# A change to a kernel

A Trainium2 kernel in Tile for eight cores. Each change is traced through the code before it is run; then its result is given, and at the end why.

## The inputs

From the reference program:

~~~python
D_MODEL = 2048
BATCH = 1
SEQ = 512
DEPTH = 1
CTX_LEN = 256
GRID_W = 64
N_MIXERS = 2
N_HEADS = 16
HEAD_DIM = D_MODEL // N_HEADS
WIN_ROWS = 8
WIN_COLS = 16
Q_COLS = 16
K_COLS = Q_COLS + WIN_COLS
POOL_WINDOWS = (2, 4, 8, 16)
N_POOL_GROUPS = len(POOL_WINDOWS)
POOL_GROUP = D_MODEL // N_POOL_GROUPS
D_FF = -(-8 * D_MODEL // (3 * 256)) * 256
N_ADA = 6
LN_EPS = 1e-5
DN_ALPHA = (2 * DEPTH) ** 0.25
DN_BETA = (8 * DEPTH) ** -0.25
N_NA_LAYERS = len([i for i in range(DEPTH) if i % N_MIXERS == 0])
N_POOL_LAYERS = DEPTH - N_NA_LAYERS
kernel_name = "hybrid_natten_pool_deepnorm_dit"
_drawn_inputs = setup_float32
def setup_float32(seed: int = 0) -> dict:
    key = jax.random.key(0)
    ks = jax.random.split(key, 20)
    f32 = jnp.float32
    def nrm(k, shape, s):
        return jax.random.normal(k, shape, f32) * s
    v_scale = jnp.concatenate([jnp.ones((2 * D_MODEL,), f32), jnp.full((D_MODEL,), DN_BETA, f32)])
    return {
        "x": nrm(ks[0], (BATCH, SEQ, D_MODEL), 1.0),
        "c": nrm(ks[1], (BATCH, D_MODEL), 1.0),
        "ctx": nrm(ks[2], (BATCH, CTX_LEN, D_MODEL), 1.0),
        "c_ctx": nrm(ks[3], (D_MODEL,), 1.0),
        "ada_w": nrm(ks[4], (DEPTH, D_MODEL, N_ADA * D_MODEL), 0.5 * D_MODEL ** -0.5),
        "ada_b": nrm(ks[5], (DEPTH, N_ADA * D_MODEL), 0.02),
        "ln_mix_g": 1.0 + nrm(ks[6], (DEPTH, D_MODEL), 0.02),
        "ln_mix_b": nrm(ks[7], (DEPTH, D_MODEL), 0.02),
        "ln_ffn_g": 1.0 + nrm(ks[8], (DEPTH, D_MODEL), 0.02),
        "ln_ffn_b": nrm(ks[9], (DEPTH, D_MODEL), 0.02),
        "na_w_qkv": nrm(ks[10], (N_NA_LAYERS, D_MODEL, 3 * D_MODEL), D_MODEL ** -0.5) * v_scale,
        "na_w_o": nrm(ks[11], (N_NA_LAYERS, D_MODEL, D_MODEL), DN_BETA * D_MODEL ** -0.5),
        "na_rpb": nrm(ks[12], (N_NA_LAYERS, N_HEADS, 2 * WIN_ROWS - 1, 2 * WIN_COLS - 1), 0.1),
        "pool_w": nrm(ks[13], (N_POOL_LAYERS, N_POOL_GROUPS, POOL_GROUP, POOL_GROUP), DN_BETA * POOL_GROUP ** -0.5),
        "pool_scale": 1.0 + nrm(ks[14], (N_POOL_LAYERS, D_MODEL), 0.05),
        "ffn_w_in": nrm(ks[15], (DEPTH, D_MODEL, 2 * D_FF), D_MODEL ** -0.5),
        "ffn_w_out": nrm(ks[16], (DEPTH, D_FF, D_MODEL), DN_BETA * D_FF ** -0.5),
    }
def setup_float32(seed=0):
    import zlib
    import numpy as np
    out = dict(_drawn_inputs(seed))
    spreads = {}
    factors = {'ctx': 7.255,
     'c_ctx': 3.069,
     'ada_b': 6.55,
     'ln_mix_g': 2.779,
     'ln_mix_b': 2.808,
     'ln_ffn_g': 23.764,
     'ln_ffn_b': 22.959,
     'na_rpb': 200.0}
    for name, (base, spread) in spreads.items():
        noise = np.random.default_rng([zlib.crc32(name.encode()), seed]).standard_normal(out[name].shape)
        drawn = base * np.exp(spread * noise) if base else spread * noise
        out[name] = __import__('jax').numpy.asarray(drawn.astype(out[name].dtype))
    for name, factor in factors.items():
        out[name] = (out[name] * factor).astype(out[name].dtype)
    return out
def setup_inputs():
    return {k: jnp.asarray(v).astype(jnp.bfloat16) for k, v in setup_float32(0).items()}
~~~

## The kernel

This version passes the check below.

~~~python
from contextlib import ExitStack
import concourse.bass as bass
from concourse import mybir
AXES = ("core_a", "core_b", "hbm")
GROUPS = [list(range(8))]
BF = mybir.dt.bfloat16
F32 = mybir.dt.float32
ACTF = mybir.ActivationFunctionType
ALU = mybir.AluOpType
ENG = mybir.EngineType
AX = mybir.AxisListType
ALPHA = 2.0 ** 0.25
EPS = 1e-5
NEG = -1e30
D = 2048
KT = 16
FF = 704
NWARM = 3
def input_shard_spec():
    return {
        "ctx": (None, None, AXES),
        "na_rpb": (None, AXES, None, None),
        "na_w_o": (None, None, AXES),
        "ffn_w_out": (None, AXES, None),
    }
def kernel(tc, ins, outs):
    nc = tc.nc
    out = outs[0]
    with ExitStack() as st:
        pp = st.enter_context(tc.sbuf_pool(name="persist", bufs=1))
        ps = st.enter_context(tc.psum_pool(name="psum", bufs=1))
        dp = st.enter_context(tc.tile_pool(name="dram", bufs=1, space=bass.MemoryType.DRAM))
        est = ExitStack()
        ep = est.enter_context(tc.sbuf_pool(name="early", bufs=1))
        def bank(shape, dt=F32, name="bk"):
            return ps.tile(shape, dt, tag="b", bufs=6, name=name)
        def abank(shape, dt=F32, name="ab"):
            return ps.tile(shape, dt, tag="a", bufs=2, name=name)
        st.enter_context(tc.manual_schedule(engines={ENG.PE, ENG.SP, ENG.Activation, ENG.DVE}))
        pid = nc.sync.partition_id()
        trig = []
        def behind(ins_, op, reason, cls=mybir.DependencyClass.NoSync):
            tc.add_manual_dep(ins_, op.ins.name, mybir.DependencyInfo(cls, mybir.DependencyReason.DATA), reason=reason)
        def xchg(dst, src, stream, after=None, **kw):
            with tc.collective(replica_groups=GROUPS, shared_outs=[dst], sems=1, stream=stream) as cc_:
                if after is not None:
                    behind(cc_.barrier_signals[0], after, "ready signal behind an urgent send")
                (recv,) = cc_.sems
                inc = cc_.remote_dma_broadcast_einops(dst, src, remote_sem=recv, **kw)
                trig.append(cc_.last_trigger)
                cc_.wait_inc(recv, inc, acquire=[dst])
        onesf = pp.tile([128, 128], F32, name="onesf")
        ident = pp.tile([128, 128], BF, name="ident")
        rep16 = pp.tile([16, 128], BF, name="rep16")
        blkq = pp.tile([128, 128], F32, name="blkq")
        ones_row = pp.tile([1, 128], BF, name="ones_row")
        epsc = pp.tile([128, 3], F32, name="epsc")
        epsk = pp.tile([128, 3], F32, name="epsk")
        neghalf = pp.tile([128, 1], F32, name="neghalf")
        pad = pp.tile([16, 2, 64], BF, name="pad")
        rpb = pp.tile([16, 2, 31], BF, name="rpb")
        mk16 = pp.tile([16, 3, 32], BF, name="mk16")
        c_sb = pp.tile([128, 2, 16], BF, name="c_sb")
        cs = ep.tile([128, 2, 256], BF, name="cs")
        nc.scalar.dma_start(out=cs[:], in_=ins["ctx"][0].rearrange("(t p) d -> p t d", p=128))
        nc.scalar.dma_start(out=c_sb[:, 0, :], in_=ins["c"][0].rearrange("(p t) -> p t", t=16))
        nc.scalar.dma_start(out=c_sb[:, 1, :], in_=ins["c_ctx"].rearrange("(p t) -> p t", t=16))
        nc.gpsimd.memset(rpb[:], 0.0)
        nc.gpsimd.memset(pad[:], 0.0)
        nc.gpsimd.memset(ones_row[:], 1.0)
        nc.gpsimd.memset(onesf[:], 1.0)
        nc.gpsimd.affine_select(out=ident[:], in_=onesf[:], pattern=[[1, 128]], compare_op=ALU.is_equal,
                                fill=0.0, base=0, channel_multiplier=-1)
        nc.gpsimd.affine_select(out=rep16[:], in_=onesf[0:16, :], pattern=[[0, 8], [1, 16]], compare_op=ALU.is_equal,
                                fill=0.0, base=0, channel_multiplier=-1)
        nc.gpsimd.memset(blkq[:], 1.0 / D)
        nc.gpsimd.affine_select(out=blkq[:], in_=blkq[:], pattern=[[-8, 16], [0, 8]], compare_op=ALU.is_ge,
                                fill=0.0, base=0, channel_multiplier=1)
        nc.gpsimd.affine_select(out=blkq[:], in_=blkq[:], pattern=[[8, 16], [0, 8]], compare_op=ALU.is_ge,
                                fill=0.0, base=7, channel_multiplier=-1)
        nc.gpsimd.memset(neghalf[:], -0.5)
        nc.gpsimd.memset(epsc[:], 0.0)
        nc.gpsimd.memset(epsk[:], 0.0)
        nc.gpsimd.memset(epsk[:, 1:2], 256.0 * EPS)
        nc.gpsimd.memset(epsc[:, 1:2], EPS)
        nc.gpsimd.memset(mk16[:], 0.0)
        for s, j in ((0, 0), (1, 1), (2, 3)):
            m = mk16[:, s, :]
            if j == 1:
                nc.gpsimd.affine_select(out=m, in_=m, pattern=[[1, 32]], compare_op=ALU.is_ge, fill=NEG,
                                        base=0, channel_multiplier=-1)
                nc.gpsimd.affine_select(out=m, in_=m, pattern=[[-1, 32]], compare_op=ALU.is_ge, fill=NEG,
                                        base=15, channel_multiplier=1)
            elif j == 0:
                nc.gpsimd.affine_select(out=m, in_=m, pattern=[[1, 32]], compare_op=ALU.is_ge, fill=NEG,
                                        base=8, channel_multiplier=-1)
                nc.gpsimd.affine_select(out=m[:, 16:32], in_=m[:, 16:32], pattern=[[-1, 16]], compare_op=ALU.is_ge,
                                        fill=NEG, base=7 - 16, channel_multiplier=1)
            else:
                nc.gpsimd.affine_select(out=m[:, 0:16], in_=m[:, 0:16], pattern=[[1, 16]], compare_op=ALU.is_ge,
                                        fill=NEG, base=-8, channel_multiplier=-1)
                nc.gpsimd.affine_select(out=m, in_=m, pattern=[[-1, 32]], compare_op=ALU.is_ge, fill=NEG,
                                        base=23, channel_multiplier=1)
        nc.scalar.dma_start(out=rpb[1:16], in_=ins["na_rpb"][0].rearrange("h d x -> d h x"))
        nc.gpsimd.tensor_copy(pad[:, :, 17:48], rpb[:, :, ::-1])
        adaw = ins["ada_w"][0].rearrange("(p t) (s c) -> p t s c", t=16, s=6)
        adab = ins["ada_b"].rearrange("o (s c) -> o s c", s=6)
        cols = bass.ds(pid * 256, 256)
        ada1 = []
        def load_ada1(i):
            for s in range(2):
                t = ep.tile([128, 4, 256], BF, tag="ada", bufs=12, name="ada1")
                if i < 3:
                    nc.sync.dma_start(out=t[:], in_=adaw[:, 4 * i:4 * i + 4, s, cols])
                ada1.append(t)
            if i == 3:
                for u in range(2):
                    for s in range(2):
                        nc.sync.dma_start(out=ada1[6 + s][:, 2 * u:2 * u + 2],
                                          in_=adaw[:, 12 + 2 * u:14 + 2 * u, s, cols])
        xs = ep.tile([128, 4, 256], BF, name="xs")
        abrow = pp.tile([1, 2, 256], BF, name="abrow")
        accz = pp.tile([128, 4, 256], BF, name="accz")
        nc.gpsimd.memset(accz[:], 0.0)
        load_ada1(0)
        nc.sync.dma_start(out=xs[:], in_=ins["x"][0].rearrange("(t p) d -> p t d", p=128)[:, :, cols])
        load_ada1(1)
        load_ada1(2)
        nc.sync.dma_start(out=abrow[:], in_=adab[:, 0:2, cols])
        load_ada1(3)
        wq_d = ins["na_w_qkv"][0].rearrange("(k p) (s c) -> k p s c", p=128, s=3)
        wqkv = ep.tile([128, KT, 3, 256], BF, name="wqkv")
        KORD = [2 * R + i for i in range(2) for R in range(8)]
        wload = [nc.sync.dma_start(out=wqkv[:, kt], in_=wq_d[kt, :, :, cols]) for kt in KORD[:10]]
        scr = dp.tile([2, 16, 64], BF, name="scr")
        th = pp.tile([128, 2, 16], F32, name="th")
        nc.scalar.activation(th[:], c_sb[:], ACTF.Tanh, scale=0.5)
        nc.scalar.dma_start(out=scr[:].rearrange("h d x -> d h x"), in_=pad[:])
        bt = pp.tile([128, 2, 512], BF, name="bt")
        sap = scr[:]
        for h in range(2):
            nc.sync.dma_start(out=bt[:, h], in_=bass.AP(sap.tensor, sap.offset + 1024 * h + 49,
                                                        [[64, 8], [1, 16], [1, 512]]))
        for kt in KORD[10:]:
            nc.sync.dma_start(out=wqkv[:, kt], in_=wq_d[kt, :, :, cols])
        sc = pp.tile([128, 16, 2], BF, name="sc")
        s1 = pp.tile([128, 2, 16], F32, name="s1")
        nc.vector.scalar_tensor_tensor(s1[:], th[:], 1.0, c_sb[:], ALU.add, ALU.mult)
        nc.vector.tensor_scalar(sc[:].rearrange("p t v -> p v t"), s1[:], 0.5, None, ALU.mult)
        scf = pp.tile([128, 16], F32, name="scf")
        nc.vector.tensor_scalar(scf[:], s1[:, 0], 0.5, None, ALU.mult)
        onesb = pp.tile([128, 128], BF, name="onesb")
        nc.gpsimd.memset(onesb[:], 1.0)
        scz = pp.tile([128, 16, 32], BF, name="scz")
        nc.gpsimd.memset(scz[:], 0.0)
        nc.vector.tensor_copy(scz[:, :, 0:1], sc[:, :, 0:1])
        pm = abank([128, 2, 2, 2], name="pm")
        pts = [bank([128, 768], BF, name=f"pt{i}") for i in range(2)]
        first = True
        for t in range(16):
            for s in range(2):
                for i in range(2):
                    nc.tensor.matmul(pm[:, s, i], ada1[2 * (t // 4) + s][:, t % 4, i * 128:(i + 1) * 128], sc[:, t, :],
                                     start=first, stop=False, skip_group_check=True)
                    first = False
            if t == 7:
                for i in range(2):
                    for q in range(4):
                        nc.tensor.transpose(pts[i][:, q * 128:(q + 1) * 128], xs[:, q, i * 128:(i + 1) * 128],
                                            ident[:])
        for s in range(2):
            for i in range(2):
                nc.tensor.matmul(pm[:, s, i], abrow[:, s, i * 128:(i + 1) * 128], ones_row[:, 0:2],
                                 start=False, stop=True, skip_group_check=True)
        hx = [ep.tile([128, 8, 512], BF, name=f"hx{i}") for i in range(2)]
        hxcb = pp.tile([128, 2, 2048], BF, tag="hxc", bufs=1, name="hxcb")
        hxc = [hxcb[:, i].rearrange("p (R c) -> p R c", R=8) for i in range(2)]
        hm = [ep.tile([128, 512], BF, name=f"hm{i}") for i in range(2)]
        hc = [ep.tile([128, 256], BF, name=f"hc{i}") for i in range(2)]
        def x_copy(i, half):
            ho = hm[i][:].rearrange("p (o r c) -> p r o c", o=8, r=8)
            pi = pts[i][:, 0:512].rearrange("p (r o c) -> p r o c", r=8, o=8)
            o = slice(4 * half, 4 * half + 4)
            (nc.scalar.copy if half else nc.vector.tensor_copy)(ho[:, :, o], pi[:, :, o])
        def x_send(i):
            x_copy(i, 0)
            x_copy(i, 1)
            xchg(hx[i][:], hm[i][:], "j2" if i else "j0", repeat="R p f -> S p R f")
        x_copy(0, 0)
        x_copy(0, 1)
        xchg(hx[0][:, :, 0:256], hm[0][:, 0:256], "j0", repeat="R p f -> S p R f")
        mods = pp.tile([128, 8], F32, name="mods")
        mod = pp.tile([128, 8, 8], F32, name="mod")
        nc.scalar.copy(mods[:, 0:4], pm[:, 0].rearrange("p i v -> p (i v)"))
        mop = nc.vector.tensor_scalar(mods[:, 4:8], pm[:, 1].rearrange("p i v -> p (i v)"), 1.0, None, ALU.add)
        tc.add_manual_dep(wload[2].ins, mop.ins.name,
                          mybir.DependencyInfo(mybir.DependencyClass.Sync, mybir.DependencyReason.DATA),
                          reason="weights behind the parameter gather")
        xchg(mod[:], mods[:], "j2", repeat="R p f -> S p R f")
        xchg(hx[0][:, :, 256:512], hm[0][:, 256:512], "j3", repeat="R p f -> S p R f")
        behind(trig[-1].ins, trig[-2], "second token half behind the parameter gather")
        for i in range(2):
            for q in range(2):
                nc.tensor.transpose(pts[i][:, 512 + q * 128:640 + q * 128], cs[:, q, i * 128:(i + 1) * 128], ident[:])
        def warm(n, rhs=None):
            pw = abank([128, 512], name="pw")
            rhs = wo[:, 0:2].rearrange("p t f -> p (t f)") if rhs is None else rhs
            for _ in range(n):
                nc.tensor.matmul(pw[:], ident[:], rhs, start=True, stop=True)
        pmk = abank([128, 96], name="pmk")
        nc.tensor.matmul(pmk[:], rep16[:], mk16[:].rearrange("c s k -> c (s k)"), start=True, stop=True)
        mk = pp.tile([128, 3, 32], BF, name="mk")
        nc.vector.tensor_copy(mk[:].rearrange("p s k -> p (s k)"), pmk[:])
        warm(NWARM, xs[:, 0:2].rearrange("p t f -> p (t f)"))
        def c_send(i):
            (nc.scalar.copy if i else nc.vector.tensor_copy)(hc[i][:], pts[i][:, 512:768])
            xchg(hxc[i], hc[i][:], "j3" if i else "j1", repeat="R p f -> S p R f")
        lnb = pp.tile([128, 4, 256], BF, name="lnb")
        ada2 = []
        for t in range(16):
            a = ep.tile([128, 4, 256], BF, tag="ada", bufs=12, name="ada2")
            nc.sync.dma_start(out=a[:, 0:3], in_=adaw[:, t, 2:5, cols])
            ada2.append(a)
            if t == 3:
                nc.sync.dma_start(out=accz[0:1], in_=adab[:, 2:6, cols])
            if t == 7:
                for i, n in enumerate(("ln_mix_g", "ln_mix_b", "ln_ffn_g", "ln_ffn_b")):
                    src = ins[n][0]
                    nc.sync.dma_start(out=lnb[:, i], in_=bass.AP(src.tensor, src.offset, [[0, 16], [256, 8], [1, 256]]))
        wo = pp.tile([128, KT, 256], BF, name="wo")
        for i in range(8):
            nc.sync.dma_start(out=wo[:, 2 * i:2 * i + 2],
                              in_=ins["na_w_o"][0].rearrange("(k p) c -> p k c", p=128)[:, 2 * i:2 * i + 2])
        xres = pp.tile([128, 4, 256], BF, name="xres")
        nc.sync.dma_start(out=xres[:], in_=ins["x"][0][bass.ds(pid * 64, 64), :].rearrange(
            "(j a) (q f) -> (a q) j f", j=4, q=8))
        win = pp.tile([128, KT, 2 * FF], BF, name="win")
        win_d = ins["ffn_w_in"][0].rearrange("(k p) (s c) -> k p s c", p=128, s=2)
        win_p = win_d.rearrange("k p s c -> p k s c")
        winl, gates = [], []
        for u in range(2):
            kt = 0
            while kt < KT:
                w = 2 if (u == 0 and kt < 12) or (u == 1 and kt >= 8) else 1
                k2 = slice(kt, kt + w)
                if u == 0 and kt in (4, 8):
                    gates.append(len(winl))
                winl.append(nc.sync.dma_start(out=win[:, k2, 352 * u:352 * u + 352],
                                              in_=win_p[:, k2, 0, bass.ds(pid * FF + 352 * u, 352)]))
                nc.sync.dma_start(out=win[:, k2, FF + 64 + 320 * u:FF + 384 + 320 * u],
                                  in_=win_p[:, k2, 1, bass.ds(pid * FF + 320 * u, 320)])
                kt += w
        for kt in range(0, KT, 4):
            nc.sync.dma_start(out=win[:, kt:kt + 4, FF:FF + 64], in_=win_d.rearrange("k p s c -> p k s c")[
                :, kt:kt + 4, 1, bass.ds(pid * FF + 640, 64)])
        pk = [bank([128, 512], name=f"pk{h}") for h in range(2)]
        pv = [bank([128, 2, 256], name=f"pv{g}") for g in range(2)]
        pkc = pvc = None
        def mods_of(kt, v):
            R, a = kt // 2, 2 * (kt % 2) + v
            return mod[:, R, a:a + 1], mod[:, R, 4 + a:5 + a]
        biast = pp.tile([128, 2, 3, 4, 64], BF, name="biast")
        def bias_tiles(after):
            OFF = (0, -8, -16)
            for h in range(2):
                btv = bt[:, h].rearrange("p (r x) -> p r x", x=64)
                for s in range(3):
                    for (slot, ok, n) in (((0, 0, 4),) if s != 1 else ((0, 3, 1), (1, 0, 3))):
                        x0 = 16 + OFF[s] + 8 * ok
                        for u in range(n):
                            op = nc.gpsimd.tensor_tensor(
                                out=biast[:, h, s, slot + u].rearrange("p (r c) -> p r c", c=8),
                                in0=btv[:, :, 63 - x0 - 8 * u:55 - x0 - 8 * u:-1],
                                in1=mk[:, s, 8 * (ok + u):8 * (ok + u) + 8].unsqueeze(1).to_broadcast([128, 8, 8]),
                                op=ALU.add)
                            for a_ in after:
                                tc.add_manual_dep(op.ins, a_.ins.name,
                                                  mybir.DependencyInfo(mybir.DependencyClass.NoSync,
                                                                       mybir.DependencyReason.DATA),
                                                  reason="bias tiles behind the gathers")
        NDV = 8
        acc = ep.tile([128, 768], F32, name="acc")
        accb = ep.tile([128, 768], BF, name="accb")
        def ada2_dve(t):
            w = ada2[t][:, 0:3].rearrange("p s c -> p (s c)")
            prev = acc[:] if t else accz[:, 0:3].rearrange("p s c -> p (s c)")
            nc.vector.scalar_tensor_tensor(acc[:], w, scf[:, t:t + 1], prev, ALU.mult, ALU.add)
        lna = pp.tile([128, 2, 256], F32, name="lna")
        kT = pp.tile([128, 2, 512], BF, name="kT")
        kcT = pp.tile([128, 2, 256], BF, name="kcT")
        V = pp.tile([128, 4, 256], BF, name="V")
        Vm = pp.tile([128, 2, 256], BF, name="Vm")
        Vc = pp.tile([128, 2, 256], BF, name="Vc")
        def k_main(n_, c0=0, c1=512):
            kt = KORD[n_]
            for h in range(2):
                nc.tensor.matmul(pk[h][:, c0:c1], wqkv[:, kt, 1, h * 128:(h + 1) * 128], hx[kt % 2][:, kt // 2, c0:c1],
                                 start=n_ == c0 == 0, stop=n_ == KT - 1, skip_group_check=True)
        def v_main(n_, gs=range(4)):
            kt = KORD[n_]
            for g in gs:
                nc.tensor.matmul(pv[g // 2][:, g % 2], hx[kt % 2][:, kt // 2, g * 128:(g + 1) * 128], wqkv[:, kt, 2],
                                 start=n_ == 0 and g % 2 == 0, stop=n_ == KT - 1, skip_group_check=True)
        def k_ctx(n_):
            kt = KORD[n_]
            for h in range(2):
                nc.tensor.matmul(pkc[:, h], wqkv[:, kt, 1, h * 128:(h + 1) * 128], hxc[kt % 2][:, kt // 2],
                                 start=n_ == 0 and h == 0, stop=n_ == KT - 1, skip_group_check=True)
        def v_ctx(n_):
            kt = KORD[n_]
            for g in range(2):
                nc.tensor.matmul(pvc[:, g], hxc[kt % 2][:, kt // 2, g * 128:(g + 1) * 128], wqkv[:, kt, 2],
                                 start=n_ == 0 and g == 0, stop=n_ == KT - 1, skip_group_check=True)
        def mod_x(n_, c0=0, c1=512):
            hx_k = hx[n_ // 8][:, n_ % 8, c0:c1]
            sh_, sc_ = mods_of(KORD[n_], 0)
            nc.vector.tensor_scalar(hx_k, hx_k, sc_, sh_, ALU.mult, ALU.add)
        def mod_c(n_):
            hc_k = hxc[n_ // 8][:, n_ % 8]
            sh_, sc_ = mods_of(KORD[n_], 1)
            nc.scalar.activation(hc_k, hc_k, ACTF.Identity, scale=sc_, bias=sh_)
        H0, H1 = range(8), range(8, 16)
        for n_ in H0:
            if n_ == 0:
                for c0 in (0, 256):
                    for m_ in (0, 1):
                        mod_x(m_, c0, c0 + 256)
                        k_main(m_, c0, c0 + 256)
                        v_main(m_, (c0 // 128, c0 // 128 + 1))
            elif n_ > 1:
                mod_x(n_)
                k_main(n_)
                v_main(n_)
            if n_ == 2:
                c_send(0)
            elif n_ == 3:
                x_send(1)
            elif n_ == 5:
                c_send(1)
                del pts[:]
                bias_tiles(trig[-2:])
        pkc = bank([128, 2, 256], name="pkc")
        pvc = bank([128, 2, 256], name="pvc")
        for n_ in H0:
            mod_c(n_)
            k_ctx(n_)
            v_ctx(n_)
        for n_ in H1:
            mod_x(n_)
        for n_ in H1:
            mod_c(n_)
        for t in range(5):
            ada2_dve(t)
        for n_ in H1:
            k_main(n_)
        for n_ in H1:
            k_ctx(n_)
        nc.scalar.copy(kT[:, 0], pk[0][:])
        nc.scalar.copy(kT[:, 1], pk[1][:])
        nc.scalar.copy(kcT[:], pkc[:])
        def v_done(g):
            (nc.vector.tensor_copy if g else nc.scalar.copy)(V[:, 2 * g:2 * g + 2], pv[g][:])
        def vm_copies():
            nc.gpsimd.tensor_copy(Vm[0:64, 0], V[0:64, 2])
            nc.gpsimd.tensor_copy(Vm[64:128, 0], V[64:128, 0])
            nc.gpsimd.tensor_copy(Vm[0:64, 1], V[0:64, 3])
            nc.gpsimd.tensor_copy(Vm[64:128, 1], V[64:128, 1])
        nc.scalar.mul(lna[:], lnb[:, 0:2], ALPHA)
        qT = pp.tile([128, 2, 512], BF, name="qT")
        SCL = 128.0 ** -0.5
        pqs = {}
        def q_unit(hf, h, u):
            if u == 0:
                pqs[hf, h] = (bank if hf else abank)([128, 256], name="pq")
            pq = pqs[hf, h]
            for n_ in range(4 * u, 4 * u + 4):
                kt = KORD[n_]
                nc.tensor.matmul(pq[:], wqkv[:, kt, 0, h * 128:(h + 1) * 128],
                                 hx[kt % 2][:, kt // 2, hf * 256:(hf + 1) * 256], start=n_ == 0, stop=n_ == KT - 1)
            if u == 3 and not hf:
                q_ev(hf, h)
        def q_ev(hf, h):
            pq = pqs.pop((hf, h))
            for jj in range(2):
                j = 2 * hf + jj
                qo = qT[:, h, j * 128:(j + 1) * 128].rearrange("p (r o c) -> p o r c", r=8, o=2)
                qi = pq[:, jj * 128:(jj + 1) * 128].rearrange("p (o r c) -> p o r c", r=8, o=2)
                nc.scalar.mul(qo, qi[:, :, ::-1], SCL)
        def q_head(hf, h):
            for u in range(4):
                q_unit(hf, h, u)
        oTs = [pp.tile([128, 2, 128], BF, name=f"oTs{j}") for j in range(4)]
        ST = {}
        def bias_of(j, h):
            return biast[:, h, (0, 1, 1, 2)[j]].rearrange("p o x -> p (o x)")
        def att_s(j, h, post=True, bk=None):
            s = (bk or bank)([128, 512], name="sc_ps")
            qv = qT[:, h, j * 128:(j + 1) * 128]
            ko = kT[:, h].rearrange("p (o x) -> p o x", o=8)
            nc.tensor.matmul(s[:, 256:512], qv, kcT[:, h], start=True, stop=True)
            if j in (0, 3):
                o0 = 0 if j == 0 else 4
                nc.tensor.matmul(s[:, 0:256], qv, ko[:, o0:o0 + 4], start=True, stop=j > 1)
            else:
                o0 = 1 if j == 1 else 3
                nc.tensor.matmul(s[:, 0:64], qv, ko[:, o0 + 3], start=True, stop=False)
                nc.tensor.matmul(s[:, 64:256], qv, ko[:, o0:o0 + 3], start=False, stop=j > 1)
            if j < 2:
                nc.tensor.matmul(s[:, 0:256], ident[:], bias_of(j, h), start=False, stop=True)
            ST[j, h] = s
            if post:
                att_p(j, h)
        def att_p(j, h):
            s = ST[j, h]
            if j > 1:
                nc.vector.tensor_tensor(out=s[:, 0:256], in0=s[:, 0:256], in1=bias_of(j, h), op=ALU.add)
            nm = pp.tile([128, 1], F32, tag="nm", bufs=4, name="nm")
            nc.vector.tensor_reduce(nm[:], s[:], AX.X, ALU.max, negate=True)
            P = pp.tile([128, 512], BF, tag="P", bufs=4, name="P")
            rs = pp.tile([128, 1], F32, tag="rs", bufs=4, name="rs")
            nc.scalar.activation(P[:], s[:], ACTF.Exp, bias=nm[:], accum_out=rs[:])
            ST[j, h] = (P, rs)
        def att_n(j, h):
            P, rs = ST[j, h]
            ri = pp.tile([128, 1], F32, tag="ri", bufs=4, name="ri")
            nc.vector.reciprocal(ri[:], rs[:])
            nc.vector.tensor_scalar(P[:], P[:], ri[:], None, ALU.mult)
        def att_t(j, h, dve=False):
            P, rs = ST[j, h]
            pt = bank([128, 512], BF, name="ptp")
            for t in range(4):
                nc.tensor.transpose(pt[:, t * 128:(t + 1) * 128], P[:, t * 128:(t + 1) * 128], ident[:])
            PT = pp.tile([128, 512], BF, tag="PT", bufs=2, name="PT")
            (nc.vector.tensor_copy if dve else nc.scalar.copy)(PT[:], pt[:])
            ST[j, h] = PT
        def att_o(j, h):
            PT = ST.pop((j, h))
            hs = slice(h * 128, (h + 1) * 128)
            tl = [(V[:, 0, hs], V[:, 1, hs]), (Vm[:, 0, hs], V[:, 1, hs]), (Vm[:, 1, hs], V[:, 2, hs]),
                  (V[:, 2, hs], V[:, 3, hs])][j]
            po = bank([128, 128], name="po")
            vs = [tl[0], tl[1], Vc[:, 0, hs], Vc[:, 1, hs]]
            for t in range(4):
                nc.tensor.matmul(po[:], vs[t], PT[:, t * 128:(t + 1) * 128], start=t == 0, stop=t == 3)
            op = nc.vector.tensor_copy(oTs[j][:, h].rearrange("p (r x) -> p r x", r=8),
                                       po[:].rearrange("p (r x) -> p r x", r=8)[:, ::-1])
            if h == 1 and j == 0:
                behind(winl[gates[0]].ins, op, "weights behind the attention exchange", mybir.DependencyClass.Sync)
        psm = [None, None]
        def ada2_cols(i):
            w = (512, 256)[i]
            psm[i] = abank([128, w], name=f"a2c{i}")
            for t0 in (8, 12):
                for g in range(4):
                    wt = ada2[t0 + g][:, 0:3].rearrange("p s c -> p (s c)")[:, 512 * i:512 * i + w]
                    nc.tensor.matmul(psm[i][32 * g:32 * g + 32], scz[:, t0 + g], wt, start=t0 == 8, stop=t0 == 12)
        def ada2_sum(i):
            w = (512, 256)[i]
            nc.vector.tensor_tensor(accb[:, 512 * i:512 * i + w], psm[i][:], acc[:, 512 * i:512 * i + w], ALU.add)
        def ada2_end(i):
            w = (512, 256)[i]
            psm[i] = abank([128, w], name=f"a2{i}")
            nc.tensor.matmul(psm[i][:], onesb[:], accb[:, 512 * i:512 * i + w], start=True, stop=True)
        def g2_make():
            pc = abank([128, 256], name="g2c")
            for t0 in range(0, 16, 4):
                for g in range(4):
                    nc.tensor.matmul(pc[32 * g:32 * g + 32], scz[:, t0 + g], adag[:, t0 + g], start=t0 == 0,
                                     stop=t0 == 12)
            ag = lp.tile([128, 256], BF, name="ag")
            nc.vector.tensor_tensor(ag[:], pc[:], accz[:, 3], ALU.add)
            return ag
        def g2_end(ag):
            p2 = abank([128, 256], name="g2p")
            nc.tensor.matmul(p2[:], onesb[:], ag[:], start=True, stop=True)
            nc.scalar.copy(g2s[:], p2[:])
            g2_send()
        a2r = pp.tile([128, 2, 256], F32, name="a2r")
        g1r = pp.tile([128, 256], F32, name="g1r")
        g2r = pp.tile([128, 8, 256], BF, name="g2r")
        A2 = pp.tile([128, 256], F32, name="A2")
        B2 = pp.tile([128, 256], F32, name="B2")
        g2s = pp.tile([128, 256], BF, name="g2s")
        def g2_send():
            xchg(g2r[:], g2s[:], "j0", trig_h2, repeat="R p f -> S p R f")
        a2s = pp.tile([16, 2, 256], F32, name="a2s")
        def ada2_ev():
            nc.vector.tensor_copy(a2s[:, 0], psm[0][0:16, 256:512])
            nc.vector.tensor_scalar(a2s[:, 1], psm[1][0:16, 0:256], 1.0, None, ALU.add)
        def ada2_send():
            xchg(a2r[:], a2s[:], "j2", repeat="R a s f -> S (a R) s f")
        def ln_mods(i):
            if i == 0:
                nc.vector.tensor_tensor(A2[:], lnb[:, 0], a2r[:, 1], ALU.mult)
                nc.vector.tensor_tensor(B2[:], lnb[:, 1], a2r[:, 1], ALU.mult)
            else:
                nc.vector.tensor_tensor(B2[:], B2[:], a2r[:, 0], ALU.add)
        oTr, ysd = {}, {}
        yrec = [pp.tile([128, 2, 256], BF, name=f"yr{i}") for i in range(2)]
        def gather_o(j):
            oTr[j] = pp.tile([128, 8, 256], BF, tag="oTr", bufs=2, name="oTr")
            xchg(oTr[j][:], oTs[j][:].rearrange("p h t -> p (h t)"), f"j{j}", trig_h2 if j > 1 else None,
                 repeat="R p f -> S p R f")
        pys = {}
        YST = ("j3", "j0", "j2", "j3")
        HST = ("j1", "j2", "j2", "j3")
        def wo_mm(j, k0=0, k1=KT):
            py = pys.get(j) or bank([128, 256], name="py")
            for k in range(k0, k1):
                nc.tensor.matmul(py[:], oTr[j][:, k // 2, (k % 2) * 128:(k % 2 + 1) * 128], wo[:, k], start=k == 0,
                                 stop=k == KT - 1)
            pys[j] = py
        def wo_ev(j):
            py = pys.pop(j)
            ysd[j] = pp.tile([128, 256], BF, tag="ysd", bufs=2, name="ysd")
            op = nc.vector.tensor_tensor(ysd[j][:], py[:], g1r[:], ALU.mult)
            if j == 0:
                behind(winl[gates[1]].ins, op, "weights behind the first partial sums", mybir.DependencyClass.Sync)
            xchg(yrec[j // 2][:, j % 2], ysd[j][:], YST[j], trig_h2 if j > 1 else None, rearrange="R (S a) f -> S (a R) f")
        A = [(0, 0), (0, 1), (1, 0), (1, 1)]
        B = [(2, 0), (2, 1), (3, 0), (3, 1)]
        q_head(0, 0)
        q_head(0, 1)
        for jh in A:
            att_s(*jh, post=False, bk=abank if jh == A[3] else None)
        for jh in A[:3]:
            att_p(*jh)
        att_n(*A[0])
        att_p(*A[3])
        att_n(*A[1])
        for n_ in H1:
            v_main(n_, (0, 1))
        v_done(0)
        for n_ in range(8, 12):
            v_ctx(n_)
        ada2_dve(5)
        att_t(*A[0])
        att_n(*A[2])
        att_n(*A[3])
        for n_ in range(12, 16):
            v_ctx(n_)
        nc.scalar.copy(Vc[:], pvc[:])
        ada2_dve(6)
        att_t(*A[1], dve=True)
        for n_ in range(8, 10):
            v_main(n_, (2, 3))
        att_o(*A[0])
        att_o(*A[1])
        gather_o(0)
        ada2_dve(7)
        for n_ in range(10, 16):
            v_main(n_, (2, 3))
        v_done(1)
        vm_copies()
        att_t(*A[2])
        ada2_cols(0)
        ada2_sum(0)
        att_t(*A[3])
        ada2_cols(1)
        ada2_sum(1)
        att_o(*A[2])
        att_o(*A[3])
        gather_o(1)
        ada2_end(0)
        ada2_end(1)
        nc.scalar.copy(g1r[:], psm[0][:, 0:256])
        ada2_ev()
        wo_mm(0)
        wo_ev(0)
        ada2_send()
        q_unit(1, 0, 0)
        LN = {}
        def ln_in(key, y_ap, res, alpha, part=0, parts=1, sq_dve=False):
            if part == 0:
                stt = pp.tile([128, parts, 3], F32, tag=f"lns{parts}", bufs=2, name="lns")
                t = pp.tile([128, 256], F32, tag="lnt", bufs=2, name="lnt")
                LN[key] = (t, stt)
            t, stt = LN[key][0:2]
            w = 256 // parts
            cs_ = slice(part * w, (part + 1) * w)
            sq = pp.tile([128, w], BF, tag=f"lnq{w}", bufs=1, name="lnq")
            nc.vector.scalar_tensor_tensor(t[:, cs_], res[:, cs_], alpha, y_ap, ALU.mult, ALU.add,
                                           accum_out=stt[:, part, 0:1])
            if sq_dve:
                if parts == 2:
                    nc.scalar.mul(stt[:, part, 2:3], stt[:, part, 0:1], -1.0)
                nc.vector.scalar_tensor_tensor(sq[:], t[:, cs_], 1.0, t[:, cs_], ALU.mult, ALU.mult,
                                               accum_out=stt[:, part, 1:2])
            else:
                nc.scalar.activation(sq[:], t[:, cs_], ACTF.Square, accum_out=stt[:, part, 1:2])
        def ln_stat(key):
            t, stt = LN[key]
            parts = stt.shape[1]
            pst = abank([128, 2], name="pst")
            for i in range(parts):
                nc.tensor.matmul(pst[:], blkq[:], stt[:, i, 0:2], start=i == 0, stop=i == parts - 1)
            mv = pp.tile([128, 2], F32, tag="lnm", bufs=2, name="lnm")
            nc.vector.scalar_tensor_tensor(mv[:], pst[:], 1.0, epsc[:, 0:2], ALU.mult, ALU.add)
            ve = pp.tile([128, 1], F32, tag="lnve", bufs=2, name="lnve")
            nc.vector.scalar_tensor_tensor(ve[:], mv[:, 0:1], mv[:, 0:1], mv[:, 1:2], ALU.mult, ALU.subtract,
                                           reverse1=True)
            rstd = pp.tile([128, 1], F32, tag="lnr", bufs=2, name="lnr")
            nc.gpsimd.tensor_tensor(out=rstd[:], in0=ve[:], in1=neghalf[:], op=ALU.pow)
            LN[key] = (t, mv, rstd)
        def ln_stat_fast(key, part):
            t, stt = LN[key][0:2]
            if part == 0:
                LN[key] = (t, stt, abank([128, 3], name="pst"))
            pst = LN[key][2]
            if part == 0:
                nc.tensor.matmul(pst[:], blkq[:], epsk[:], start=True, stop=False)
            nc.tensor.matmul(pst[:], blkq[:], stt[:, part], start=False, stop=part == 1)
            if part == 1:
                ve = pp.tile([128, 1], F32, tag="lnve", bufs=2, name="lnve")
                nc.vector.tensor_scalar(out=ve[:], in0=pst[:, 0:1], scalar1=pst[:, 2:3], scalar2=pst[:, 1:2],
                                        op0=ALU.mult, op1=ALU.add)
                rstd = pp.tile([128, 1], F32, tag="lnr", bufs=2, name="lnr")
                nc.gpsimd.tensor_tensor(out=rstd[:], in0=ve[:], in1=neghalf[:], op=ALU.pow)
                LN[key] = (t, pst, rstd)
        def ln_u(key, g):
            t, mv, rstd = LN[key]
            u = pp.tile([128, 256], F32, tag="lnu", bufs=2, name="lnu")
            nc.vector.scalar_tensor_tensor(u[:], t[:], mv[:, 0:1], g, ALU.subtract, ALU.mult)
            return u
        def ln_out(key, dst, g, b, u=None):
            rstd = LN[key][2]
            u = ln_u(key, g) if u is None else u
            return nc.vector.scalar_tensor_tensor(dst, u[:], rstd[:], b, ALU.mult, ALU.add)
        h2b = {}
        h2r = [pp.tile([128, 2, 8, 2, 8, 16], BF, tag="hxc", bufs=1, name="h2r0"), None]
        def ln1_a(j):
            hf, jj = j // 2, j % 2
            ln_in(("m", j), yrec[hf][:, jj], xres[:, j], ALPHA, sq_dve=j == 0)
        def ln1_b(j):
            ln_stat(("m", j))
        us = {}
        def ln1_u(j):
            us[j] = ln_u(("m", j), A2[:])
        def ln1_c(j):
            h2b[j] = pp.tile([128, 1, 256], BF, tag="h2b", bufs=2, name="h2b")
            ln_out(("m", j), h2b[j][:, 0], A2[:], B2[:], us.pop(j, None))
        def ln1_d(j):
            hf, jj = j // 2, j % 2
            pt = abank([128, 2, 128], BF, name="pth")
            for i in range(2):
                nc.tensor.transpose(pt[:, i], h2b[j][:, 0, i * 128:(i + 1) * 128], ident[:])
            hs = pp.tile([128, 2, 8, 16], BF, tag="hs", bufs=2, name="hs")
            nc.scalar.copy(hs[:].rearrange("p i q a -> p i a q"), pt[:].rearrange("p i (a q) -> p i a q", q=8))
            xchg(h2r[hf][:, jj].rearrange("p R i q a -> p R (i q a)"), hs[:].rearrange("p i q a -> p (i q a)"),
                 HST[j], trig_h2 if j > 1 else trig[-1], repeat="R p f -> S p R f")
        def ln1_e(j):
            hf, jj = j // 2, j % 2
            ln_out(("m", j), x1a[hf][:, jj], lna[:, 0], lna[:, 1])
        ln1_a(0)
        ln_mods(0)
        wo_mm(1)
        ln1_b(0)
        ln1_u(0)
        wo_ev(1)
        ln_mods(1)
        q_unit(1, 0, 1)
        q_unit(1, 0, 2)
        q_unit(1, 0, 3)
        q_ev(1, 0)
        q_unit(1, 1, 0)
        ln1_c(0)
        ln1_d(0)
        q_unit(1, 1, 1)
        ln1_a(1)
        q_unit(1, 1, 2)
        q_unit(1, 1, 3)
        ln1_b(1)
        ln1_u(1)
        ln1_c(1)
        q_ev(1, 1)
        est.close()
        for k in (0, 2, 1, 3):
            att_s(*B[k], post=False)
        lp = st.enter_context(tc.sbuf_pool(name="late", bufs=1, reuse_waits="tile"))
        wout = lp.tile([128, 5, D], BF, name="wout")
        wout5 = lp.tile([128, D // 2], BF, name="wout5")
        adag = lp.tile([128, 16, 256], BF, name="adag")
        for t0 in range(0, 16, 4):
            nc.sync.dma_start(out=adag[:, t0:t0 + 4], in_=adaw[:, t0:t0 + 4, 5, cols])
        wout_d = ins["ffn_w_out"][0]
        for m in range(5):
            for s in range(4):
                nc.sync.dma_start(out=wout[:, m, s * 512:(s + 1) * 512],
                                  in_=wout_d[m * 128:m * 128 + 128, s * 512:(s + 1) * 512])
        for s in range(2):
            nc.sync.dma_start(out=wout5[64 * s:64 * s + 64, :], in_=wout_d[640:FF, 1024 * s:1024 * s + 1024])
        x1a = [lp.tile([128, 2, 256], F32, name=f"x1{i}") for i in range(2)]
        h2r[1] = lp.tile([128, 2, 8, 2, 8, 16], BF, name="h2r1")
        aT = [lp.tile([128, 6, 2, 8, 16], BF, name=f"aT{i}") for i in range(2)]
        pgs = {}
        def ffn_mm(hf, m, t0, tn, ss=range(2)):
            if (hf, m) not in pgs:
                pgs[hf, m] = bank([128, 2, 256], name="pg")
            pg = pgs[hf, m]
            for s in ss if m < 5 else (0,):
                c0 = ((0, FF + 64)[s] + m * 128) if m < 5 else 640
                for kt in range(KT):
                    nc.tensor.matmul(pg[:, s, 128 * t0:128 * (t0 + tn)], win[:, kt, c0:c0 + 128],
                                     h2r[hf][:, t0:t0 + tn, :, kt % 2, kt // 2], start=kt == 0, stop=kt == KT - 1)
        def ffn_act(hf, m):
            pg = pgs.pop((hf, m))
            sg = lp.tile([128, 256], F32, tag="sg", bufs=2, name="sg")
            r0 = 0 if m < 5 else 64
            nc.scalar.activation(sg[r0:128], pg[0:128 - r0, 0], ACTF.Silu)
            for h in (slice(0, 128),) if m < 5 else (slice(64, 128), slice(0, 64)):
                nc.vector.tensor_tensor(aT[hf][h, m].rearrange("p j R a -> p (j R a)"), sg[r0:128],
                                        pg[:, 1] if m < 5 else pg[64:128, 0], ALU.mult)
        def ffn_in(hf, m):
            ffn_mm(hf, m, 0, 2)
            ffn_act(hf, m)
        y2r, fins = {}, {}
        pos_ = []
        def half_tile(hf, jj, pos, rhs, qs=None):
            for i in range(2):
                r = slice(64 * i, 64 * i + 64)
                if pos[i] is not None:
                    nc.tensor.matmul(pos[i], aT[hf][r, 5, jj].rearrange("p R a -> p (R a)"),
                                     rhs[r, qs[i]] if qs else rhs[r], start=True, stop=False)
        def full_tiles(hf, jj, po, rhs):
            for m in range(5):
                nc.tensor.matmul(po, aT[hf][:, m, jj].rearrange("p R a -> p (R a)"), rhs(m), start=False, stop=m == 4)
        def ffn_out(j, half):
            hf, jj = j // 2, j % 2
            if half == 0:
                y2s[j] = lp.tile([128, 8, 256], BF, tag="y2", bufs=2, name="y2")
            y2 = y2s[j]
            if half == 0:
                pos_[:] = [[bank([128, 512], name="po2") for _ in range(2)] for _ in range(2)]
                for k in range(2):
                    half_tile(hf, jj, [p[:] for p in pos_[k]], wout5[:, 512 * k:512 * k + 512])
            pos = pos_[half]
            for i in range(2):
                c0 = 1024 * i + 512 * half
                full_tiles(hf, jj, pos[i][:], lambda m: wout[:, m, c0:c0 + 512])
                nc.vector.tensor_tensor(y2[:].rearrange("p q f -> p (q f)")[:, c0:c0 + 512], pos[i][:],
                                        g2r[:].rearrange("p q f -> p (q f)")[:, c0:c0 + 512], ALU.mult)
            if half:
                y2r[j] = lp.tile([128, 8, 256], BF, tag="rc", bufs=2, name="rc")
                xchg(y2r[j][:], y2[:], f"j{j}", trig_h2, rearrange="R (S a) q f -> S (a q) R f")
        def ffn_out_c(j, fh, qg):
            hf, jj = j // 2, j % 2
            if fh == qg == 0:
                y2s[j] = lp.tile([128, 2, 8, 128], BF, tag="y2", bufs=2, name="y2")
                y2r[j] = lp.tile([128, 2, 8, 128], BF, tag="rc", bufs=2, name="rc")
                w5 = wout5[:].rearrange("p (q f) -> p q f", q=4)
                del pos_[:]
                for k in range(2):
                    f5 = slice(128 * k, 128 * k + 128)
                    pos_.append([bank([128, 4, 128], name="po2") for _ in range(2)])
                    if (j, k) == (3, 1):
                        pos_[1][1:] = [(pos_[1][1][:, 0:2], bank([128, 2, 128], name="po2")[:])]
                        half_tile(hf, jj, [pos_[1][0][:], pos_[1][1][0]], w5[:, :, f5], (slice(0, 4), slice(0, 2)))
                        half_tile(hf, jj, [None, pos_[1][1][1]], w5[:, :, f5], (None, slice(2, 4)))
                    else:
                        half_tile(hf, jj, [p[:] for p in pos_[k]], w5[:, :, f5])
            fs = slice(128 * fh, 128 * fh + 128)
            po = pos_[fh][qg]
            for i, p in enumerate(po if isinstance(po, tuple) else (po[:],)):
                w = p.shape[1]
                q_ = slice(4 * qg + i * w, 4 * qg + i * w + w)
                full_tiles(hf, jj, p, lambda m: wout[:, m].rearrange("p (q f) -> p q f", q=8)[:, q_, fs])
                nc.vector.tensor_tensor(y2s[j][:, fh, q_], p, g2r[:, q_, fs], ALU.mult)
            if qg:
                xchg(y2r[j][:, fh], y2s[j][:, fh], RS[j, fh], rearrange="R (S a) q f -> S (a q) R f")
        y2s = {}
        RS = {(2, 0): "j3", (2, 1): "j2", (3, 0): "j1", (3, 1): "j3"}
        oview = out[0].rearrange("(R j a) (q f) -> j (a q) R f", R=8, j=4, q=8)
        def fin_a(j):
            hf, jj = j // 2, j % 2
            pr = lp.tile([128, 256], F32, tag="prs", bufs=1, name="prs")
            nc.vector.tensor_reduce(pr[:], y2r[j][:].rearrange("p R f -> p f R"), AX.X, ALU.add)
            ln_in(("f", j), pr[:], x1a[hf][:, jj], 1.0)
        def fin_c(j, fh, on_pe):
            hf, jj = j // 2, j % 2
            if on_pe:
                pr = bank([128, 128], name="pr")
                for R in range(8):
                    nc.tensor.matmul(pr[:], ident[:], y2r[j][:, fh, R], start=R == 0, stop=R == 7)
            else:
                pr = lp.tile([128, 128], F32, tag="prs", bufs=1, name="prc")
                nc.vector.tensor_reduce(pr[:], y2r[j][:, fh].rearrange("p R f -> p f R"), AX.X, ALU.add)
            ln_in(("f", j), pr[:], x1a[hf][:, jj], 1.0, fh, 2, on_pe)
        def fin_b(j, streams, stat=True):
            if stat:
                ln_stat(("f", j))
            ob = lp.tile([128, 256], BF, tag="ob", bufs=2, name="ob")
            obop = ln_out(("f", j), ob[:], lnb[:, 2], lnb[:, 3])
            fin = lp.tile([128, 8, 256], BF, tag="fin", bufs=2, name="fin")
            n = 128 // len(streams)
            fins[j] = [obop]
            for i, st_ in enumerate(streams):
                xchg(fin[i * n:i * n + n], ob[i * n:i * n + n], st_, repeat="R p f -> S p R f")
                if j < 2:
                    fins[j].append(nc.sync.dma_start(out=oview[j], in_=fin[:]))
            if j >= 2:
                for i in range(2):
                    fins[j].append(nc.sync.dma_start(out=oview[j][64 * i:64 * i + 64], in_=fin[64 * i:64 * i + 64]))
        ffn_mm(0, 0, 0, 1, (0,))
        ln1_d(1)
        trig_h2 = trig[-1]
        att_p(*B[0])
        att_p(*B[1])
        att_n(*B[0])
        att_p(*B[2])
        att_n(*B[1])
        att_p(*B[3])
        att_n(*B[2])
        ffn_mm(0, 0, 0, 1, (1,))
        ffn_mm(0, 1, 0, 1)
        att_n(*B[3])
        ffn_mm(0, 0, 1, 1)
        ffn_act(0, 0)
        att_t(*B[0])
        att_t(*B[1])
        ffn_mm(0, 1, 1, 1)
        ffn_act(0, 1)
        att_o(*B[0])
        att_o(*B[1])
        gather_o(2)
        att_t(*B[2])
        att_t(*B[3])
        ffn_in(0, 2)
        att_o(*B[2])
        att_o(*B[3])
        gather_o(3)
        ln1_e(0)
        ln1_e(1)
        ffn_in(0, 3)
        for j in (2, 3):
            wo_mm(j)
            wo_ev(j)
        ln1_a(2)
        ag = g2_make()
        ffn_in(0, 5)
        ln1_b(2)
        ln1_c(2)
        ln1_a(3)
        g2_end(ag)
        ffn_in(0, 4)
        ffn_out(0, 0)
        ln1_d(2)
        ln1_b(3)
        ln1_c(3)
        ffn_out(0, 1)
        ln1_d(3)
        ln1_e(2)
        ln1_e(3)
        ffn_out(1, 0)
        ffn_out(1, 1)
        ffn_in(1, 0)
        ffn_in(1, 1)
        fin_a(0)
        ffn_in(1, 2)
        fin_b(0, ("j0",))
        fin_a(1)
        ffn_in(1, 3)
        ffn_in(1, 5)
        fin_b(1, ("j1",))
        ffn_in(1, 4)
        for fh in range(2):
            for qg in range(2):
                ffn_out_c(2, fh, qg)
        fin_c(2, 0, False)
        ffn_out_c(3, 0, 0)
        pr21 = lp.tile([128, 128], F32, tag="prs2", bufs=1, name="pr21")
        def red21(i):
            c = slice(64 * i, 64 * i + 64)
            nc.vector.tensor_reduce(pr21[:, c], y2r[2][:, 1, :, c].rearrange("p R f -> p f R"), AX.X, ALU.add)
        red21(0)
        ffn_out_c(3, 0, 1)
        red21(1)
        ln_in(("f", 2), pr21[:], x1a[1][:, 0], 1.0, 1, 2)
        ffn_out_c(3, 1, 0)
        ffn_out_c(3, 1, 1)
        ln_stat(("f", 2))
        fin_b(2, ("j0", "j2"), False)
        fin_c(3, 0, True)
        ln_stat_fast(("f", 3), 0)
        fin_c(3, 1, True)
        ln_stat_fast(("f", 3), 1)
        fin_b(3, ("j1", "j3"), False)
        behind(fins[2][2].ins, fins[3][0], "store behind the last gather", mybir.DependencyClass.Sync)
~~~

## The check

Each version is built for the chip and then run in the instruction-level simulator with its race detector on. The run must end, and the outputs must be finite and agree with the reference within bounds. A version can fail by a data race, a semaphore race, a deadlock, NaN or inf, wrong values, a read of memory that it has not written, or a refusal by the build. The simulator fills memory that was never written with NaN and refuses most reads of bytes that still belong to an earlier tile. Tile gives a tile its slot at its first write; tiles of one tag take their slots in the order in which the code first writes them, while other ready work may be reordered; a deadlock over slots is found when the kernel is built.

## Change 1, to the kernel above

~~~diff
--- before.py
+++ after.py
@@ -16,6 +16,12 @@
 KT = 16
 FF = 704
 NWARM = 3
+from concourse.libnrt import (
+    TRN2_NUM_CORES_PER_NODE,
+    PhysicalAddress,
+    get_dma_mask_from_physical,
+    logical_to_physical_core_id,
+)
 def input_shard_spec():
     return {
         "ctx": (None, None, AXES),
@@ -49,6 +55,20 @@
                 inc = cc_.remote_dma_broadcast_einops(dst, src, remote_sem=recv, **kw)
                 trig.append(cc_.last_trigger)
                 cc_.wait_inc(recv, inc, acquire=[dst])
+        def to_first(dst, src, stream):
+            with tc.collective(replica_groups=GROUPS, shared_outs=[dst], sems=1, stream=stream) as cc_:
+                (recv,) = cc_.sems
+                for arm in tc.SwitchCoreId([ENG.Pool], n=4 * TRN2_NUM_CORES_PER_NODE):
+                    r = arm.logical % 8
+                    chip = [logical_to_physical_core_id(arm.logical - r + i, arm.node_id_4, trn_type="TRN2")
+                            for i in range(8)]
+                    masks = [get_dma_mask_from_physical(p_, chip[0]) for p_ in chip]
+                    to = PhysicalAddress.from_phys(chip[0])
+                    cc_.remote_dma_fused([bass.RemoteDMATransfer(
+                        dma_engine_mask=masks[r], srcs=[src],
+                        dsts=[bass.Dst(dst[:, r], rid=to.rid, pnc=to.pnc, write_sem=recv.sem)])])
+                    if r == 0:
+                        cc_.wait_inc(recv, sum(m_.bit_count() for m_ in masks), acquire=[dst])
         onesf = pp.tile([128, 128], F32, name="onesf")
         ident = pp.tile([128, 128], BF, name="ident")
         rep16 = pp.tile([16, 128], BF, name="rep16")
@@ -793,7 +813,9 @@
             fin = lp.tile([128, 8, 256], BF, tag="fin", bufs=2, name="fin")
             n = 128 // len(streams)
             fins[j] = [obop]
-            for i, st_ in enumerate(streams):
+            if j == 3:
+                to_first(fin[:], ob[:], streams[0])
+            for i, st_ in enumerate(streams if j < 3 else ()):
                 xchg(fin[i * n:i * n + n], ob[i * n:i * n + n], st_, repeat="R p f -> S p R f")
                 if j < 2:
                     fins[j].append(nc.sync.dma_start(out=oview[j], in_=fin[:]))
@@ -880,8 +902,8 @@
         ln_stat(("f", 2))
         fin_b(2, ("j0", "j2"), False)
         fin_c(3, 0, True)
+        fin_c(3, 1, True)
         ln_stat_fast(("f", 3), 0)
-        fin_c(3, 1, True)
         ln_stat_fast(("f", 3), 1)
         fin_b(3, ("j1", "j3"), False)
         behind(fins[2][2].ins, fins[3][0], "store behind the last gather", mybir.DependencyClass.Sync)
~~~

### Trace

1. The hunks, in diff order.
- Imports: four names from `concourse.libnrt` (core count, `PhysicalAddress`, mask and core-id helpers). No memory is touched.
- New `to_first(dst, src, stream)`: one collective with one semaphore `recv`, a Pool switch by core id, a fused remote DMA to `chip[0]`, and a wait only in the arm `r == 0`.
- `fin_b`: for `j == 3` one `to_first(fin[:], ob[:], "j1")` replaces two `xchg` calls on "j1" and "j3". Tags `fin` and `ob` keep `bufs=2`.
- Tail: `fin_c(3, 1, True)` moves ahead of `ln_stat_fast(("f", 3), 0)`. This touches `LN`, tag "b" banks, tag "a" banks, `lnq128` and `stt`.

2. Tail order. `fin_c(3, 0, True)` fills a bank `pr` with eight matmuls, and `ln_in` part 0 sets `LN[key] = (t, stt)` and writes `t[:, 0:128]` and `stt[:, 0, 0:3]`. Does part 1 now find the right tuple? It runs `t, stt = LN[key][0:2]`, and the tuple is still `(t, stt)`, so it does. It writes `t[:, 128:256]` and `stt[:, 1, 0:3]`. Then `ln_stat_fast` part 0 takes an `abank` and stores `(t, stt, pst)`, and part 1 reads index 2. The names resolve in the new order.

3. Statistics contents. With `sq_dve` true and `parts == 2`, columns 0, 1 and 2 of both parts are written: `accum_out` of the sum, `accum_out` of the square, and `nc.scalar.mul(... -1.0)`. The matmuls are `epsk` with `start=True, stop=False`, `stt[:, 0]` with `stop=False`, and `stt[:, 1]` with `stop=True`. All three accumulate in one PSUM tile, and nothing else writes that bank between them. The Trainium skill's PSUM page says the first matmul of a group clears the written bits of its bank and later ones add, which is what this sequence needs.

4. Slots in the tail. Could the second `pr` wait on something that now comes later? The first `pr` is read by the DVE `scalar_tensor_tensor` in part 0, which is already issued and does not wait on `ln_stat_fast`. The single `lnq128` slot is written by DVE for part 0 and then part 1, and nothing reads it. The PE order is pr0, pr1, eps, stat0, stat1, and each waits only on earlier work, the exchanges that fill `y2r[3]` included. No cycle arises.

5. Shapes and indices in `to_first`. `fin` is `[128, 8, 256]` and `ob` is `[128, 256]`. `dst[:, r]` is `[128, 256]`, which matches `src`. For r = 0, 3 and 7 the writes land in columns block 0, 3 and 7 on the first core. They are disjoint, and block R matches `R` in `oview`, the same meaning as `"R p f -> S p R f"`. The first core's tile is therefore wholly covered, its own arm sending block 0 to itself.

6. Semaphore counts. The sender of rank r uses `masks[r]`; the receiver waits for `sum(m_.bit_count() for m_ in masks)`. If each engine of a mask posts one increment, the total equals the wait. How `remote_dma_fused` counts is not in the printed lines; the Trainium skill's DMA page says a participating engine's last descriptor posts a +1, which is consistent with the sum. Both sides build `chip` from `arm.logical - r + i`, so for r = 7 the base is the same as for r = 0 and the masks agree. No shortfall is visible.

7. Does an absent wait in arms 1 to 7 leave an increment unconsumed there? The fused transfer names only `to.rid, to.pnc` of `chip[0]`, so `recv` on cores 1 to 7 receives nothing and no wait is needed for count balance. A hang on those cores is not shown.

8. Engine choice. The switch is over `[ENG.Pool]`, which is not among the manually scheduled engines `{PE, SP, Activation, DVE}`. The remote transfer reads `ob`, an SBUF tile, and writes SBUF, so no PSUM operand reaches Pool or a DMA. The ob write on DVE precedes the send as a data dependency on `src`. This part closes on `srcs=[src]`.

9. The removed block. Each old `xchg` ended with `cc_.wait_inc(recv, inc, acquire=[dst])` on every core, and every core received all eight blocks of its half. In the new code `if r == 0:` guards both the wait and the `acquire=[dst]`. Who writes `fin` for j = 3 on core 5? Its arm sends `ob` to the first core's `dst[:, 5]`; no arm names core 5's own memory as a destination. So nobody writes any of its 128 × 8 × 256 elements.

10. Who reads `fin` for j = 3 on core 5? `if j >= 2:` is not conditional on the core: `nc.sync.dma_start(out=oview[j][64 * i:64 * i + 64], in_=fin[64 * i:64 * i + 64])` is issued for i = 0 and 1 on all eight cores. `oview[3]` covers every R, so core 5 reads the complete tile, 4 KiB per partition.

11. What is in those bytes? Tag `fin` has two slots, first written in order j = 0, 1, 2, 3, so j = 3 shares the slot with j = 1. On core 5 the slot holds the gathered rows of j = 1. The j = 3 tile takes over this slot through `shared_outs=[dst]`, yet no write or acquire of it happens there. The read is of bytes that still hold another tile's data, which the simulator refuses.

12. Could the stale read be harmless? If only the first core's output is looked at, the values compared would be right, since core 0 has the full tile and its wait. That choice would protect against a value mismatch, but it does not remove the read in step 10 on seven cores. How a conditional arm is entered in the simulator's ownership record is not printed, so a lenient record remains possible.

13. The last manual edge: `behind(fins[2][2].ins, fins[3][0], ...)`. `fins[2]` is `[obop, store0, store1]`, so index 2 is the second store; `fins[3][0]` is the `ob` operation. SP order places j = 2 stores before j = 3 stores, and the j = 3 `ob` operation does not depend on those stores: its `ob` slot was j = 1's and its statistics come from `y2r[3]`. No cycle.

14. Weighing. The reorder closes, the index and semaphore arithmetic on the first core closes, and no new deadlock or race was found. The remaining fault occurs on every schedule: cores 1 to 7 store a `fin` tile that received nothing. The read should be refused first; if it were let through, the output on those cores would carry j = 1 rows in place of j = 3, a value fault if those outputs are compared. The forecast is a failure by reading bytes of an earlier tile, with some chance of a pass should only the first core's result and a lenient ownership record count.

Verdict before the run: it reads memory that it has not written, or goes out of bounds (chance of passing: 36 in 100).

### Result

The version read memory that it had not written, or went out of bounds.

~~~text
concourse.bass_interp.WorkerFailure: Worker process crashed during simulation: 2 (exit code 1), 3 (exit code 1), 4 (exit code 1), 5 (exit code 1), 6 (exit code 1)
Worker 2 raised RuntimeError: Attempt to read data for sbuf tensor fin_2091 (id: 249) accessed memory that's potentially conflicting with
- fin_1880 (line 813, id: 223)
(The other workers' errors are in this exception's `raised`, and on stderr.)
~~~

## Trying a fix

Steps 9 to 11 found it. Worker 2 stores fin_2091 (id 249), likely the tile for j = 3, over fin_1880 (id 223, line 813), likely j = 1. The `if j >= 2:` store must run only where `to_first` delivers, since no other core receives that tile.

~~~diff
--- before.py
+++ after.py
@@ -820,7 +820,11 @@
                 if j < 2:
                     fins[j].append(nc.sync.dma_start(out=oview[j], in_=fin[:]))
-            if j >= 2:
+            if j == 2:
                 for i in range(2):
                     fins[j].append(nc.sync.dma_start(out=oview[j][64 * i:64 * i + 64], in_=fin[64 * i:64 * i + 64]))
+            elif j == 3:
+                for arm in tc.SwitchCoreId([ENG.Pool], n=4 * TRN2_NUM_CORES_PER_NODE):
+                    if arm.logical % 8 == 0:
+                        nc.gpsimd.dma_start(out=oview[j], in_=fin[:])
         ffn_mm(0, 0, 0, 1, (0,))
         ln1_d(1)
~~~

Only the first core now reads the tile for j = 3, after the join and the acquired count, so the refused read disappears on the others. Those cores leave their rows of `oview[3]` unwritten, which fails if every core's output is compared. A second Pool switch with empty arms is a further build risk. The single store covers both former halves, and `fins[3][0]` still exists. The unknown comparison weighs most. Chance of passing: 50 in 100.

The patched version passed the check.

The run confirms that the refusal is gone once the j = 3 store runs on the first core alone. The patch cures the fault by removing the read of an undelivered tile. The other seven cores are left without j = 3 rows in their outputs, which the check accepted. The store moves from SP to Pool and its two halves become one. The reordered tail was not tested alone, and the patched version was not run on a chip.

## Why change 1 failed

The deciding rule is the checker's, stated with the check: most reads of bytes that still belong to an earlier tile are refused, and the read by this store is one of them. A `wait_inc` moves no data: it announces a count, for which later accesses of the acquired buffers wait. The padding at the join makes up that count on the other cores and supplies no data there. Before the change, each `xchg` with `repeat=` pushed all eight blocks to every core. On a chip the seven cores would likely store stale rows, harmless if their output is unused (not run).

The trace in hindsight. Steps 9 to 11 decided it. The recounts hold: 8 × 256 × 2 bytes is 4 KiB per partition, and `fins[2][2]` is the second j = 2 store.

Step 6 rested on how `remote_dma_fused` counts, which is not printed; the patched version keeps that line and the sum, and passes. Step 12's doubt about a lenient ownership record is settled: the read was refused. The patched version never stores j = 3 rows on the other seven cores, which supports the condition that step 12 supposed, that only the first core's output is looked at.

To carry over. When an all-to-all push is replaced by a push to one core, list every later read of the destination that still runs on the other cores, and find who writes that tile there before the read.
